# A change to a kernel

A Trainium2 kernel in Tile for eight cores. Each change is traced through the code before it is run; then its result is given, and at the end why.

## The inputs

From the reference program:

~~~python
D_MODEL = 1024
BATCH = 1
SEQ = 2048
DEPTH = 2
N_A_LAYERS = DEPTH // 2
N_B_LAYERS = DEPTH - N_A_LAYERS
CHUNK = 128
A_EXPAND = 2
A_WIDTH = A_EXPAND * D_MODEL
A_GROUPS = 16
A_GROUP_DIM = A_WIDTH // A_GROUPS
HEAD_DIM = 64
N_Q_HEADS = D_MODEL // HEAD_DIM
N_KV_HEADS = max(1, N_Q_HEADS // 8)
Q_PER_KV = N_Q_HEADS // N_KV_HEADS
B_WIDTH = N_Q_HEADS * HEAD_DIM
KV_WIDTH = N_KV_HEADS * HEAD_DIM
WINDOW = 128
ROPE_THETA = 10000.0
EPS = 1e-5
kernel_name = "yoco_gmlp_swa_sink_hybrid"
_drawn_inputs = setup_float32
def setup_float32(seed: int = 0) -> dict:
    key = jax.random.key(0)
    ks = jax.random.split(key, 20)
    f32 = jnp.float32
    nrm = lambda k, shp, sc: jax.random.normal(k, shp, f32) * sc
    return {
        "x": nrm(ks[0], (BATCH, SEQ, D_MODEL), 1.0),
        "a_norm_g": 1.0 + nrm(ks[1], (N_A_LAYERS, D_MODEL), 0.02),
        "a_w_in": nrm(ks[2], (N_A_LAYERS, D_MODEL, 3 * A_WIDTH), D_MODEL ** -0.5),
        "a_ln_g": 1.0 + nrm(ks[3], (N_A_LAYERS, A_WIDTH), 0.02),
        "a_ln_b": nrm(ks[4], (N_A_LAYERS, A_WIDTH), 0.02),
        "a_ws": nrm(ks[5], (N_A_LAYERS, A_GROUPS, CHUNK, CHUNK), 0.5 * CHUNK ** -0.5),
        "a_bs": 1.0 + nrm(ks[6], (N_A_LAYERS, A_GROUPS, CHUNK), 0.02),
        "a_w_out": nrm(ks[7], (N_A_LAYERS, A_WIDTH, D_MODEL), 0.5 * A_WIDTH ** -0.5),
        "kv_norm_g": 1.0 + nrm(ks[8], (D_MODEL,), 0.02),
        "w_kv": nrm(ks[9], (D_MODEL, 2 * KV_WIDTH), D_MODEL ** -0.5),
        "b_kv": nrm(ks[10], (2 * KV_WIDTH,), 0.02),
        "b_norm_g": 1.0 + nrm(ks[11], (N_B_LAYERS, D_MODEL), 0.02),
        "b_w_in": nrm(ks[12], (N_B_LAYERS, D_MODEL, 2 * B_WIDTH), D_MODEL ** -0.5),
        "b_bq": nrm(ks[13], (N_B_LAYERS, B_WIDTH), 0.02),
        "b_sinks": nrm(ks[14], (N_B_LAYERS, N_Q_HEADS), 1.0),
        "b_w_out": nrm(ks[15], (N_B_LAYERS, B_WIDTH, D_MODEL), B_WIDTH ** -0.5),
        "final_norm_g": 1.0 + nrm(ks[16], (D_MODEL,), 0.02),
    }
def setup_float32(seed=0):
    import zlib
    import numpy as np
    out = dict(_drawn_inputs(seed))
    spreads = {}
    factors = {'a_norm_g': 5.861,
     'a_ln_g': 8.0,
     'a_ln_b': 8.0,
     'a_bs': 8.0,
     'kv_norm_g': 8.0,
     'b_kv': 4.956,
     'b_norm_g': 8.0,
     'b_bq': 8.0,
     'b_sinks': 64.0,
     'final_norm_g': 8.179}
    for name, (base, spread) in spreads.items():
        noise = np.random.default_rng([zlib.crc32(name.encode()), seed]).standard_normal(out[name].shape)
        drawn = base * np.exp(spread * noise) if base else spread * noise
        out[name] = __import__('jax').numpy.asarray(drawn.astype(out[name].dtype))
    for name, factor in factors.items():
        out[name] = (out[name] * factor).astype(out[name].dtype)
    return out
def setup_inputs():
    return {k: jnp.asarray(v).astype(jnp.bfloat16) for k, v in setup_float32(0).items()}
~~~

## The kernel

This version passes the check below.

~~~python
import ml_dtypes
import numpy as np
from concourse import bass, mybir
from concourse.libnrt import PhysicalAddress, get_dma_mask_from_physical, logical_to_physical_core_id
BF = mybir.dt.bfloat16
F32 = mybir.dt.float32
ALU = mybir.AluOpType
ACT = mybir.ActivationFunctionType
AX = mybir.AxisListType
EPS = 1e-5
NEG = -1.0e30
def input_shard_spec():
    return {"x": (None, ("core_a", "core_b", "hbm"), None)}
def _tables():
    pos = np.arange(2048, dtype=np.float32)
    inv = (np.float32(10000.0) ** (-np.arange(0, 64, 2, dtype=np.float32) / np.float32(64))).astype(np.float32)
    ang = (pos[:, None] * inv[None, :]).astype(np.float32)
    cos, sin = np.cos(ang), np.sin(ang)
    t = np.concatenate([cos, cos, -sin, sin], axis=1).astype(np.float32)
    t = t.reshape(8, 2, 128, 128).transpose(0, 2, 1, 3).reshape(8, 128, 256)
    neg = np.zeros((8, 128, 1), np.float32)
    neg[0] = NEG / 64
    return np.ascontiguousarray(np.concatenate([t, neg], axis=2))
def _masks():
    p, f = np.arange(128)[:, None], np.arange(128)[None, :]
    mc, ml = (f >= p), (f <= p)
    m = np.concatenate([mc, ml], axis=1)
    return np.ascontiguousarray(m.astype(ml_dtypes.bfloat16))
def kernel(tc, ins, outs):
    with tc.manual_schedule(engines={mybir.EngineType.PE, mybir.EngineType.Activation, mybir.EngineType.DVE, mybir.EngineType.SP}):
        _kernel(tc, ins, outs)
def _kernel(tc, ins, outs):
    nc = tc.nc
    out = outs[0]
    table = nc.inline_tensor(_tables(), name="rope_table")
    eye_t = nc.inline_tensor(np.eye(128, dtype=ml_dtypes.bfloat16), name="eye_table")
    mask_t = nc.inline_tensor(_masks(), name="mask_table")
    with tc.tile_pool(name="const", bufs=1) as cp, tc.tile_pool(name="work", bufs=2) as wk, \
            tc.tile_pool(name="wts", bufs=13) as wp, \
            tc.tile_pool(name="ps", bufs=1, space=bass.MemoryType.PSUM) as pp:
        def bank(i, shape, dt=F32):
            return pp.tile(shape, dt, tag=f"b{i}", name=f"ps{i}")
        ident = cp.tile([128, 128], BF, name="ident")
        nc.scalar.dma_start(ident[:], eye_t[:, :])
        gla = cp.tile([8, 128], BF, name="gla")
        x = cp.tile([128, 2, 1024], BF, name="x")
        nc.sync.dma_start(x[:, 0, :], ins["x"][0, 0:128, :])
        nc.sync.dma_start(gla[:], ins["a_norm_g"][0].rearrange("(k p) -> k p", p=128))
        nc.sync.dma_start(x[:, 1, :], ins["x"][0, 128:256, :])
        wv = ins["a_w_in"][0].rearrange("(k p) n -> p k n", p=128)
        def wload(view, k0, n0, eng=nc.sync):
            t = wp.tile([128, 4, 512], BF, tag="w", name="w")
            eng.dma_start(t[:], view[:, k0:k0 + 4, n0:n0 + 512])
            return t
        def wload_rows(view, f0):
            t = wp.tile([128, 2, 1024], BF, tag="w", name="wr")
            nc.sync.dma_start(t[:], view[:, f0:f0 + 2, :])
            return t
        Wv = []
        for nb in range(2):
            Wv.append([wload(wv, k0, 2048 + nb * 512) for k0 in (0, 4)])
            if nb == 1:
                ws = cp.tile([128, 1, 2048], BF, name="ws", tag="T4a")
                nc.sync.dma_start_transpose(ws[:], ins["a_ws"][0].rearrange("g t s -> (g t) s"))
        masks = cp.tile([128, 256], BF, name="masks")
        mc4 = masks[:, 0:128].unsqueeze(1).to_broadcast([128, 4, 128])
        mc = masks[:, 0:128]
        gl = cp.tile([48, 128], BF, name="gl")
        nc.gpsimd.dma_start(gl[16:32, :], ins["a_ln_g"][0].rearrange("(k p) -> k p", p=128))
        nc.gpsimd.dma_start(gl[32:48, :], ins["a_ln_b"][0].rearrange("(k p) -> k p", p=128))
        nc.gpsimd.dma_start(gl[0:8, :], ins["b_norm_g"][0].rearrange("(k p) -> k p", p=128))
        nc.gpsimd.dma_start(gl[8:16, :], ins["kv_norm_g"][:].rearrange("(k p) -> k p", p=128))
        nc.gpsimd.dma_start(masks[:], mask_t[:, :])
        bqr = cp.tile([1, 1024], BF, name="bqr")
        nc.gpsimd.dma_start(bqr[:], ins["b_bq"][:])
        bkvr = cp.tile([1, 256], BF, name="bkvr")
        nc.gpsimd.dma_start(bkvr[:], ins["b_kv"][:].rearrange("(o n) -> o n", o=1))
        sk = cp.tile([128, 16], BF, name="sk")
        nc.gpsimd.dma_start(sk[:], ins["b_sinks"][0].partition_broadcast(128))
        tab = cp.tile([128, 257], F32, name="tab")
        pid = nc.gpsimd.partition_id()
        nc.gpsimd.dma_start(tab[:], table[bass.ds(pid, 1), :, :].rearrange("o p n -> (o p) n"))
        mhalf = cp.tile([128, 1], F32, name="mhalf")
        nc.vector.memset(mhalf[:], -0.5)
        ones = cp.tile([128, 512], BF, name="ones")
        nc.vector.memset(ones[:], 1.0)
        ones_f = cp.tile([128, 128], F32, name="ones_f")
        nc.vector.memset(ones_f[:], 1.0)
        warm = bank(7, [128, 512])
        act_table = cp.tile([128, 1], F32, name="act_table")
        nc.scalar.activation(act_table[:], mhalf[:], ACT.Silu)
        for _ in range(5):
            nc.tensor.matmul(warm[:], ones[:, 0:128], ones[:], start=True, stop=True)
        def pow_rs(dst, src, scale):
            t = wk.tile([128, 1], F32, tag="pw", name="pw")
            nc.vector.tensor_scalar(t[:], src, scale, EPS, ALU.mult, ALU.add)
            nc.gpsimd.tensor_tensor(dst, t[:], mhalf[:], ALU.pow)
        ga_ps = bank(6, [128, 8], BF)
        nc.tensor.transpose(ga_ps[:], gla[:], ident[0:8, 0:8])
        ag = cp.tile([128, 8], F32, name="ag")
        nc.vector.tensor_copy(ag[:], ga_ps[:])
        ident_f = cp.tile([128, 128], F32, name="ident_f")
        xT = cp.tile([128, 8, 256], BF, name="xT", tag="T4d")
        rx = cp.tile([128, 2], F32, name="rx")
        ssx = [wk.tile([128, 1], F32, tag="ss", name="ss") for c in range(2)]
        for c in range(2):
            junk = wk.tile([128, 1024], BF, tag="junk", name="junk", bufs=1)
            nc.scalar.activation(junk[:], x[:, c, :], ACT.Square, accum_out=ssx[c][:])
            for hh in range(2):
                tp = bank(c * 2 + hh, [128, 4, 128], BF)
                for k in range(4):
                    kk = hh * 4 + k
                    nc.tensor.transpose(tp[:, k, :], x[:, c, kk * 128:(kk + 1) * 128], ident[:])
                nc.vector.tensor_tensor(xT[:, hh * 4:hh * 4 + 4, c * 128:(c + 1) * 128], tp[:], ag[:, hh * 4:hh * 4 + 4].unsqueeze(2).to_broadcast([128, 4, 128]), ALU.mult)
        Wv += [[wload(wv, k0, 2048 + nb * 512, nc.scalar) for k0 in (0, 4)] for nb in (2, 3)]
        Wu, Wg = [], []
        for nb in range(4):
            Wg.append([wload(wv, k0, 4096 + nb * 512) for k0 in (0, 4)])
            Wu.append([wload(wv, k0, nb * 512) for k0 in (0, 4)])
            if nb == 0:
                bsb = cp.tile([128, 16, 128], BF, name="bsb", tag="gath1")
                nc.sync.dma_start(bsb[:].rearrange("p g t -> p (g t)"), ins["a_bs"][0].rearrange("g t -> (g t)").partition_broadcast(128))
        wov = ins["a_w_out"][0].rearrange("(k p) n -> p k n", p=128)
        Wo = [wload_rows(wov, f) for f in range(0, 16, 2)]
        wkv = cp.tile([128, 8, 256], BF, name="wkv")
        nc.sync.dma_start(wkv[:], ins["w_kv"][:].rearrange("(k p) n -> p k n", p=128))
        fg = cp.tile([128, 1024], BF, name="fg")
        nc.sync.dma_start(fg[:], ins["final_norm_g"][:].partition_broadcast(128))
        wbv = ins["b_w_in"][0].rearrange("(k p) n -> p k n", p=128)
        Wbq = [[wload(wbv, k0, nb * 512) for k0 in (0, 4)] for nb in range(2)]
        Wbg = [[wload(wbv, k0, 1024 + nb * 512) for k0 in (0, 4)] for nb in range(2)]
        wbo = ins["b_w_out"][0].rearrange("(k p) n -> p k n", p=128)
        Wbo = [wload_rows(wbo, f) for f in range(0, 8, 2)]
        vraw_ = cp.tile([128, 2, 2048], F32, name="vraw", tag="T16")
        vraw = [vraw_[:, c, :] for c in range(2)]
        vst = [cp.tile([128, 4, 6], F32, name=f"vst{c}") for c in range(2)]
        vh_ = cp.tile([128, 2, 2048], BF, name="vh", tag="T8b")
        vh = [vh_[:, c, :] for c in range(2)]
        wsT = cp.tile([128, 16, 128], BF, name="wsT", tag="T4b")
        Cc = cp.tile([128, 16, 128], F32, name="Cc", tag="T8a")
        rx2 = cp.tile([128, 2], F32, name="rx2")
        rb = cp.tile([128, 256], F32, name="rb")
        gt = cp.tile([128, 48], F32, name="gt")
        gt32 = cp.tile([128, 16], F32, name="gt32")
        def vblock(nb):
            pss = [bank(4 + c if nb == 0 else nb * 2 % 4 + c, [128, 512]) for c in range(2)]
            for kh in ((0, 8),) if nb else ((0, 4), (4, 8)):
                for c in range(2):
                    for k in range(*kh):
                        nc.tensor.matmul(pss[c][:], xT[:, k, c * 128:(c + 1) * 128], Wv[nb][k // 4][:, k % 4, :], start=(k == 0), stop=(k == 7))
            for c in range(2):
                nc.scalar.copy(vraw[c][:, nb * 512:(nb + 1) * 512], pss[c][:])
                nc.vector.bn_stats(vst[c][:, nb, :], pss[c][:])
        vblock(0)
        for c in range(2):
            pow_rs(rx[:, c:c + 1], ssx[c][:], 1.0 / 1024)
        nc.vector.tensor_copy(ident_f[:], ident[:])
        nc.vector.tensor_tensor(rx2[:], rx[:], rx[:], ALU.mult)
        dgs = []
        for c in range(2):
            dg = wk.tile([128, 128], F32, tag="dg", name="dg")
            nc.vector.tensor_scalar(dg[:], ident_f[:], rx[:, c:c + 1], None, ALU.mult)
            dgs.append(dg)
        vblock(1)
        rb_ps = bank(7, [128, 256])
        for c in range(2):
            nc.tensor.matmul(rb_ps[:, c * 128:(c + 1) * 128], ones_f[:], dgs[c][:], start=True, stop=True)
        nc.scalar.copy(rb[:], rb_ps[:])
        gt_ps = bank(6, [128, 48], BF)
        nc.tensor.transpose(gt_ps[:], gl[:], ident[0:48, 0:48])
        nc.vector.tensor_copy(gt[:], gt_ps[:])
        lng, lnb = gt[:, 16:32], gt[:, 32:48]
        nc.vector.tensor_scalar(gt32[:], gt[:, 0:16], 32.0, None, ALU.mult)
        bg, kvg = gt32[:, 0:8], gt32[:, 8:16]
        nc.vector.tensor_tensor(wsT[:], ws[:].rearrange("p o (g t) -> p (o g) t", g=16), mc.unsqueeze(1).to_broadcast([128, 16, 128]), ALU.mult)
        vblock(2)
        rss = {}
        def cc_mm(q):
            rs = bank(4 + q, [128, 4, 128])
            nc.tensor.matmul(rs[:].rearrange("p a b -> p (a b)"), ones[:, 0:128], wsT[:, q * 4:q * 4 + 4, :].rearrange("p a b -> p (a b)"), start=True, stop=True)
            rss[q] = rs
        def make_cc(q):
            for g in range(4):
                gi = q * 4 + g
                nc.scalar.activation(Cc[:, gi, :], rss[q][:, g, :], ACT.Copy, scale=lnb[:, gi:gi + 1])
            sl_ = slice(q * 4, q * 4 + 4)
            nc.gpsimd.tensor_tensor(Cc[:, sl_, :], Cc[:, sl_, :], bsb[:, sl_, :], ALU.add)
        vblock(3)
        for q in range(4):
            cc_mm(q)
        mv = cp.tile([128, 2, 2], F32, name="mv")
        for c in range(2):
            nc.vector.bn_aggr(mv[:, c, :], vst[c][:].rearrange("p a b -> p (a b)"))
        sv_ = cp.tile([128, 2], F32, name="sv_")
        nc.vector.tensor_tensor(sv_[:], mv[:, :, 1], rx2[:], ALU.mult)
        nc.vector.tensor_scalar(sv_[:], sv_[:], EPS, None, ALU.add)
        rv = cp.tile([128, 2], F32, name="rv")
        nc.gpsimd.tensor_tensor(rv[:], sv_[:], mhalf[:].to_broadcast([128, 2]), ALU.pow)
        sc_ = cp.tile([128, 2], F32, name="sc_")
        nm = cp.tile([128, 1], F32, name="nm")
        def make_vh():
            nc.vector.tensor_tensor(sc_[:], rv[:], rx[:], ALU.mult)
            nc.vector.tensor_scalar(nm[:], mv[:, 1, 0:1], sc_[:, 1:2], -1.0, ALU.mult, ALU.mult)
            nc.vector.tensor_scalar(vh[0][:], vraw[0][:], mv[:, 0, 0:1], sc_[:, 0:1], ALU.subtract, ALU.mult)
            nc.scalar.activation(vh[1][:], vraw[1][:], ACT.Identity, bias=nm[:], scale=sc_[:, 1:2])
        yT = cp.tile([128, 16, 256], BF, name="yT", tag="T8c")
        uss = {}
        LAG = 3
        for i in range(16 + LAG):
            if i < 16:
                nb, co = i // 4, (i % 4) * 128
                ps_u, ps_g = bank(i % 2, [128, 256]), bank(2 + i % 2, [128, 256])
                for k in range(8):
                    nc.tensor.matmul(ps_g[:], Wg[nb][k // 4][:, k % 4, co:co + 128], xT[:, k, :], start=(k == 0), stop=(k == 7))
                for k in range(8):
                    nc.tensor.matmul(ps_u[:], Wu[nb][k // 4][:, k % 4, co:co + 128], xT[:, k, :], start=(k == 0), stop=(k == 7))
                gs = wk.tile([128, 256], F32, tag="gs", name="gs")
                nc.vector.tensor_tensor(gs[:], ps_g[:], rb[:], ALU.mult)
                sl = wk.tile([128, 256], F32, tag="sl", name="sl")
                nc.scalar.activation(sl[:], gs[:], ACT.Silu)
                us = wk.tile([128, 256], F32, tag="us", name="us", bufs=4)
                nc.vector.tensor_tensor(us[:], ps_u[:], sl[:], ALU.mult)
                uss[i] = us
                if i == 0:
                    make_vh()
                if i < 4:
                    make_cc(i)
            m = i - LAG
            if m >= 0:
                ps_s = bank(4 + m % 4, [128, 256])
                for c in range(2):
                    nc.tensor.matmul(ps_s[:, c * 128:(c + 1) * 128], vh[c][:, m * 128:(m + 1) * 128], wsT[:, m, :], start=True, stop=True)
                s2 = wk.tile([128, 2, 128], F32, tag="s2", name="s2")
                nc.vector.scalar_tensor_tensor(s2[:], ps_s[:].rearrange("p (c t) -> p c t", c=2), lng[:, m:m + 1], Cc[:, m, :].unsqueeze(1).to_broadcast([128, 2, 128]), ALU.mult, ALU.add)
                s3 = wk.tile([128, 256], F32, tag="s3", name="s3", bufs=2)
                nc.gpsimd.tensor_tensor(s3[:], uss[m][:], rb[:], ALU.mult)
                nc.vector.tensor_tensor(yT[:, m, :], s2[:].rearrange("p c t -> p (c t)"), s3[:], ALU.mult)
        nc.scalar.activation(act_table[:], mhalf[:], ACT.Exp)
        mli = cp.tile([128, 128], mybir.dt.int32, name="mli")
        nc.vector.tensor_copy(mli[:], masks[:, 128:256])
        skn = cp.tile([128, 16], F32, name="skn")
        for n in range(2):
            for hf in range(2):
                nc.vector.tensor_scalar(skn[:, n * 8 + hf * 4:n * 8 + hf * 4 + 4], sk[:, n * 8:n * 8 + 8].rearrange("p (j h) -> p h j", h=2)[:, hf, :], -1.0, None, ALU.mult)
        khalo = [cp.tile([128, 256], BF, name=f"khalo{hf}") for hf in range(2)]
        for hf in range(2):
            rows = slice(64 - hf * 64, 128 - hf * 64)
            nc.vector.tensor_scalar(khalo[hf][rows, :], ones[rows, 0:256], tab[rows, 256:257], None, ALU.mult)
        fg32 = cp.tile([128, 1024], F32, name="fg32", tag="T4e")
        hres = [cp.tile([128, 1024], F32, name=f"hres{c}") for c in range(2)]
        hsp = cp.tile([128, 4, 1024], BF, name="hsp", tag="T8b")
        hhi, hlo = [hsp[:, c, :] for c in range(2)], [hsp[:, 2 + c, :] for c in range(2)]
        hTk_ = cp.tile([128, 2, 8, 128], BF, name="hTk", tag="T4a")
        hTb_ = cp.tile([128, 2, 8, 128], BF, name="hTb", tag="T4b")
        hTk, hTb = [hTk_[:, c] for c in range(2)], [hTb_[:, c] for c in range(2)]
        def rnorm32_part(n, ps, base, hr):
            ss = wk.tile([128, 1], F32, tag=f"ss{n}", name="ss")
            sl_ = slice(n * 512, n * 512 + 512)
            nc.vector.tensor_tensor(hr[:, sl_], ps[:], base[:, sl_], ALU.add)
            junk = wk.tile([128, 512], BF, tag="junk2", name="junk2")
            nc.scalar.activation(junk[:], hr[:, sl_], ACT.Square, accum_out=ss[:])
            return ss
        def rnorm32_end(dst, s_):
            t = wk.tile([128, 1], F32, tag="pw", name="pw")
            nc.vector.tensor_scalar(t[:], s_[0][:], s_[1][:], 1024 * EPS, ALU.add, ALU.add)
            nc.gpsimd.tensor_tensor(dst, t[:], mhalf[:], ALU.pow)
        def wa_mm(c, pss, f0, f1):
            for f in range(f0, f1):
                for n in range(2):
                    nc.tensor.matmul(pss[n][:], yT[:, f, c * 128:(c + 1) * 128], Wo[f // 2][:, f % 2, n * 512:(n + 1) * 512], start=(f == 0), stop=(f == 15))
        rhs_ = {}
        def hchain_a(c, pss):
            rhs_[c] = wk.tile([128, 1], F32, tag="rh", name="r")
            rnorm32_end(rhs_[c][:], [rnorm32_part(n, pss[n], x[:, c, :], hres[c]) for n in range(2)])
        def hchain_b(c):
            r = rhs_[c]
            for n in range(2):
                sl_ = slice(n * 512, n * 512 + 512)
                nc.scalar.activation(hhi[c][:, sl_], hres[c][:, sl_], ACT.Copy, scale=r[:])
                nc.vector.scalar_tensor_tensor(hlo[c][:, sl_], hres[c][:, sl_], r[:], hhi[c][:, sl_], ALU.mult, ALU.subtract)
        def transpose_h_pe(c):
            tps = []
            for q in range(2):
                tp = bank(q, [128, 4, 128])
                for k in range(4):
                    kk = (q * 4 + k) * 128
                    nc.tensor.matmul(tp[:, k, :], hhi[c][:, kk:kk + 128], ident[:], start=True, stop=False)
                    nc.tensor.matmul(tp[:, k, :], hlo[c][:, kk:kk + 128], ident[:], start=False, stop=True)
                tps.append(tp)
            return tps
        def hT_dve(dst, gn, tps, c, q):
            sl_ = slice(q * 4, q * 4 + 4)
            nc.vector.tensor_tensor(dst[c][:, sl_, :], tps[q][:], gn[:, sl_].unsqueeze(2).to_broadcast([128, 4, 128]), ALU.mult)
        def hTk_act(tps, c, q):
            for k in range(4):
                nc.scalar.activation(hTk[c][:, q * 4 + k, :], tps[q][:, k, :], ACT.Copy, scale=kvg[:, q * 4 + k:q * 4 + k + 1])
        kvb = [cp.tile([128, 384], BF, name=f"kvb{i}") for i in range(3)]
        def rope(dst_a, dst_b, ps, n, c):
            cosb = tab[:, c * 128:c * 128 + 64].unsqueeze(1).to_broadcast([128, n, 64])
            p3 = ps.rearrange("p (h d) -> p h d", d=64)
            b3 = dst_b.rearrange("p (h d) -> p h d", d=64)
            nc.vector.tensor_tensor(dst_a.rearrange("p (h d) -> p h d", d=64), p3, cosb, ALU.mult)
            for hf in range(2):
                s_ = tab[:, c * 128 + 64 + hf * 32:c * 128 + 96 + hf * 32].unsqueeze(1).to_broadcast([128, n, 32])
                nc.vector.tensor_tensor(b3[:, :, hf * 32:hf * 32 + 32], p3[:, :, (1 - hf) * 32:(2 - hf) * 32], s_, ALU.mult)
        krs = {}
        vf = [cp.tile([128, 128], F32, name=f"vf{c}") for c in range(2)]
        vd = [cp.tile([128, 128], BF, name=f"vd{c}") for c in range(2)]
        def v_diff(c):
            nc.gpsimd.tensor_tensor(vd[c][:], vf[c][:], kvb[c][:, 256:384], ALU.subtract)
        def kv_mm(c):
            ps = bank(2, [128, 256])
            for k in range(8):
                nc.tensor.matmul(ps[:], hTk[c][:, k, :], wkv[:, k, :], start=(k == 0), stop=False)
            nc.tensor.matmul(ps[:], ones[0:1, 0:128], bkvr[:], start=False, stop=True)
            nc.scalar.copy(kvb[1 + c][:, 256:384], ps[:, 128:256])
            nc.scalar.copy(vf[c][:], ps[:, 128:256])
            krs[c] = ps
        def k_rope(c):
            ps = krs[c]
            ra = wk.tile([128, 128], F32, tag="ka", name="ra")
            rb_ = wk.tile([128, 128], F32, tag="kb", name="rb_")
            rope(ra[:], rb_[:], ps[:, 0:128], 2, c)
            kr = wk.tile([128, 2, 2, 64], BF, tag="kr", name="kr")
            for d in range(2):
                nc.vector.tensor_tensor(kr[:, :, d, :], ra[:].rearrange("p (h d) -> p h d", d=64), rb_[:].rearrange("p (h d) -> p h d", d=64), ALU.add)
            krs[c] = kr
        def k_tr(c):
            tp = bank(3, [128, 2, 128], BF)
            for h in range(2):
                nc.tensor.transpose(tp[:, h, :], krs[c][:, h, :, :].rearrange("p a b -> p (a b)"), ident[:])
            nc.scalar.copy(kvb[1 + c][:, 0:256], tp[:].rearrange("p a b -> p (a b)"))
        sg_ = cp.tile([128, 2, 1024], F32, name="sg", tag="T8a")
        sg = [sg_[:, c] for c in range(2)]
        gps = {}
        def gate_parts(c, n):
            ps = bank(6 + n, [128, 512])
            gps[c, n] = ps
            for k in range(8):
                yield nc.tensor.matmul(ps[:], hTb[c][:, k, :], Wbg[n][k // 4][:, k % 4, :], start=(k == 0), stop=(k == 7))
            if (c, n) != (0, 1):
                gate_tanh(c, n)
        def gate_tanh(c, n):
            nc.scalar.activation(sg[c][:, n * 512:(n + 1) * 512], gps[c, n][:], ACT.Tanh, scale=0.5)
        def gate_end(c, n):
            sl_ = slice(n * 512, n * 512 + 512)
            nc.vector.scalar_tensor_tensor(sg[c][:, sl_], sg[c][:, sl_], 1.0, gps[c, n][:], ALU.add, ALU.mult)
        qT_ = cp.tile([128, 4, 4, 128], BF, name="qT", tag="T4c")
        qT = [[qT_[:, 2 * c + n] for n in range(2)] for c in range(2)]
        qrs = {}
        def q_parts(c, n, bk):
            ps = bank(bk, [128, 512])
            qrs[c, n] = ps
            for k in range(8):
                yield nc.tensor.matmul(ps[:], hTb[c][:, k, :], Wbq[n][k // 4][:, k % 4, :], start=(k == 0), stop=False)
            yield nc.tensor.matmul(ps[:], ones[0:1, 0:128], bqr[:, n * 512:(n + 1) * 512], start=False, stop=True)
        def q_mm(*args):
            for _ in q_parts(*args):
                pass
        def q_rope(c, n):
            ps = qrs[c, n]
            a = wk.tile([128, 512], F32, tag="qa", name="qa")
            b = wk.tile([128, 512], F32, tag="qb", name="qb")
            rope(a[:], b[:], ps[:], 8, c)
            qr = wk.tile([128, 512], BF, tag="qr", name="qr")
            nc.gpsimd.tensor_tensor(qr[:], a[:], b[:], ALU.add)
            qrs[c, n] = qr
        def q_tr(c, n, bk, evac=nc.scalar.copy):
            tp = bank(bk, [128, 4, 128], BF)
            for j in range(4):
                nc.tensor.transpose(tp[:, j, :], qrs[c, n][:, j * 128:(j + 1) * 128], ident[:])
            if c == 1:
                evac(qT[c][n][:], tp[:])
            else:
                for hf in range(2):
                    rows = slice(hf * 64, hf * 64 + 64)
                    evac(qT0[hf][n][rows], tp[rows])
        yy = cp.tile([128, 4, 1024], BF, name="yy", tag="T8c")
        yB = [yy[:, c] for c in range(2)]
        qT0 = [qT[0], [yy[:, 2, n * 512:(n + 1) * 512].rearrange("p (j t) -> p j t", j=4) for n in range(2)]]
        nc.gpsimd.memset(qT_[64:128, 0:2], 1.0)
        nc.gpsimd.memset(yy[0:64, 2], 1.0)
        units = [(c, n, hf) for c in (1, 0) for n in range(2) for hf in range(2)]
        st = {}
        def hs(t, n, hf):
            return t[:, n * 512:(n + 1) * 512].rearrange("p (j h d) -> p h j d", h=2, d=64)[:, hf, :, :]
        def scores(u):
            c, n, hf = units[u]
            prev, cur = kvb[c], kvb[c + 1]
            rows = slice(hf * 64, hf * 64 + 64)
            b0 = u % 2 * 2
            pps, cps = bank(b0, [128, 4, 128]), bank(b0 + 1, [128, 4, 128])
            for j in range(4):
                if c == 0:
                    nc.tensor.matmul(pps[:, j, :], qT0[hf][n][:, j, :], khalo[hf][:, n * 128:(n + 1) * 128], start=True, stop=True)
                else:
                    nc.tensor.matmul(pps[:, j, :], qT[c][n][rows, j, :], prev[rows, n * 128:(n + 1) * 128], start=True, stop=True)
            qc = qT[1][n] if c else qT0[hf][n]
            for j in range(4):
                nc.tensor.matmul(cps[:, j, :], qc[rows, j, :], cur[rows, n * 128:(n + 1) * 128], start=True, stop=True)
            st[u] = dict(pps=pps, cps=cps)
        def select(u):
            s = st[u]
            nc.vector.copy_predicated(s["pps"][:], mli[:].unsqueeze(1).to_broadcast([128, 4, 128]), s["cps"][:])
        def rowmax(u):
            s = st[u]
            s["mx"] = wk.tile([128, 4], F32, tag="mx", name="mx")
            nc.vector.reduce_max(s["mx"][:], s["pps"][:], AX.X)
        def negmax(u):
            c, n, hf = units[u]
            s = st[u]
            s0 = n * 8 + hf * 4
            nb = wk.tile([128, 4], F32, tag="nb", name="nb")
            nc.vector.scalar_tensor_tensor(nb[:], s["mx"][:], -0.125, skn[:, s0:s0 + 4], ALU.mult, ALU.min)
            es = wk.tile([128, 4], F32, tag="es", name="es")
            nc.gpsimd.tensor_tensor(es[:], nb[:], skn[:, s0:s0 + 4], ALU.subtract)
            s["nb"], s["es"] = nb, es
        def exps(u):
            c, n, hf = units[u]
            s = st[u]
            P = wk.tile([128, 4, 128], BF, tag="P", name="P")
            dn = wk.tile([128, 4], F32, tag="dn", name="dn")
            for j in range(4):
                nc.scalar.activation(P[:, j, :], s["pps"][:, j, :], ACT.Exp, bias=s["nb"][:, j:j + 1], scale=0.125, accum_out=dn[:, j:j + 1])
            nc.scalar.activation(s["es"][:], s["es"][:], ACT.Exp)
            den = wk.tile([128, 4], F32, tag="den", name="den")
            nc.gpsimd.tensor_tensor(den[:], dn[:], s["es"][:], ALU.add)
            s["P"], s["den"] = P, den
        def p_tr(u, bk=4, evac=nc.scalar.copy):
            c, n, hf = units[u]
            s = st[u]
            tp = bank(bk, [128, 4, 128], BF)
            for j in range(4):
                nc.tensor.transpose(tp[:, j, :], s["P"][:, j, :], ident[:])
            pr = wk.tile([128, 4, 128], BF, tag="pr", name="pr")
            evac(pr[:], tp[:])
            s["pr"] = pr
        def recip(u):
            c, n, hf = units[u]
            s = st[u]
            den = s["den"]
            nc.vector.reciprocal(den[:], den[:])
            sd = wk.tile([128, 4, 64], F32, tag="sd", name="sd")
            nc.gpsimd.tensor_tensor(sd[:], hs(sg[c], n, hf), den[:].unsqueeze(2).to_broadcast([128, 4, 64]), ALU.mult)
            s["sd"] = sd
        def pmask(u):
            s = st[u]
            pr = s["pr"]
            pTc = wk.tile([128, 4, 128], BF, tag="pTc", name="pTc")
            nc.vector.tensor_tensor(pTc[:], pr[:], mc4, ALU.mult)
            s["pTc"] = pTc
        def pv(u, bk=5):
            c, n, hf = units[u]
            s = st[u]
            vp = kvb[c][:, 256 + n * 64:256 + n * 64 + 64]
            vc = vd[c][:, n * 64:n * 64 + 64]
            o = bank(bk, [128, 4, 64])
            for j in range(4):
                nc.tensor.matmul(o[:, j, :], s["pr"][:, j, :], vp, start=True, stop=False)
                nc.tensor.matmul(o[:, j, :], s["pTc"][:, j, :], vc, start=False, stop=True)
            s["o"] = o
        def y_out(u):
            c, n, hf = units[u]
            s = st[u]
            nc.vector.scalar_tensor_tensor(hs(yB[c], n, hf), s["o"][:], 0.5, s["sd"][:], ALU.mult, ALU.mult)
        yBT = [yy[:, 2 + c].rearrange("p (k r) -> p k r", k=8) for c in range(2)]
        fo_ = cp.tile([128, 2, 1024], BF, name="fo", tag="T4d")
        fo = [fo_[:, c] for c in range(2)]
        def y_tr(c, ns, bk, evac=nc.scalar.copy):
            tp = bank(bk, [128, 4 * len(ns), 128], BF)
            for k in range(4 * len(ns)):
                kk = (ns[0] * 4 + k) * 128
                nc.tensor.transpose(tp[:, k, :], yB[c][:, kk:kk + 128], ident[:])
            evac(yBT[c][:, ns[0] * 4:ns[0] * 4 + 4 * len(ns), :], tp[:])
        def wb_parts(c, n, ps, k0, k1):
            for k in range(k0, k1):
                yield nc.tensor.matmul(ps[:], yBT[c][:, k, :], Wbo[k // 2][:, k % 2, n * 512:(n + 1) * 512], start=(k == 0), stop=(k == 7))
        def wb_mm(*args):
            for _ in wb_parts(*args):
                pass
        fin = {}
        def final_part(c, i, ps, lo, w):
            if i == 0:
                fin[c] = [wk.tile([128, 1024], F32, tag="h2", name="h2", bufs=1), wk.tile([128, 1], F32, tag="rh", name="r"), []]
            h2, r, sums = fin[c]
            nc.vector.tensor_tensor(h2[:, lo:lo + w], ps, hres[c][:, lo:lo + w], ALU.add)
        def final_sq(c, i, lo, w, dve=False):
            h2, r, sums = fin[c]
            ss = wk.tile([128, 1], F32, tag=f"ss{i}", name="ss")
            junk = wk.tile([128, 512], BF, tag="junk2", name="junk2")
            if dve:
                nc.vector.scalar_tensor_tensor(junk[:, 0:w], h2[:, lo:lo + w], 1.0, h2[:, lo:lo + w], ALU.mult, ALU.mult, accum_out=ss[:])
            else:
                nc.scalar.activation(junk[:, 0:w], h2[:, lo:lo + w], ACT.Square, accum_out=ss[:])
            sums.append(ss)
        def final_eps(c):
            s0 = fin[c][2][0]
            nc.vector.tensor_scalar(s0[:], s0[:], 1024 * EPS, None, ALU.add)
        def final_r(c):
            h2, r, sums = fin[c]
            if len(sums) == 2:
                rnorm32_end(r[:], sums)
            else:
                t = wk.tile([128, 1], F32, tag="pw", name="pw")
                nc.vector.tensor_scalar(t[:], sums[2][:], sums[1][:], sums[0][:], ALU.add, ALU.add)
                nc.gpsimd.tensor_tensor(r[:], t[:], mhalf[:], ALU.pow)
        h2gs = {}
        def final_gain(c):
            h2g = wk.tile([128, 512], F32, tag="h2g", name="h2g", bufs=1)
            nc.gpsimd.tensor_tensor(h2g[:], fin[c][0][:, 0:512], fg32[:, 0:512], ALU.mult)
            h2gs[c] = h2g
        def final_b(c):
            h2, r, _ = fin[c]
            if c in h2gs:
                nc.scalar.activation(fo[c][:, 0:512], h2gs[c][:], ACT.Copy, scale=r[:])
            for n in range(1 if c in h2gs else 0, 2):
                sl_ = slice(n * 512, n * 512 + 512)
                nc.vector.scalar_tensor_tensor(fo[c][:, sl_], h2[:, sl_], r[:], fg32[:, sl_], ALU.mult, ALU.mult)
        gath = [cp.tile([128, 8, 1024], BF, name=f"gath{c}", tag=["T16", "gath1"][c]) for c in range(2)]
        with tc.collective(replica_groups=[list(range(8))], shared_outs=[kvb[0][:], gath[0][:], gath[1][:]], sems=10) as cc:
            def send_halo():
                for arm in tc.SwitchCoreId([mybir.EngineType.Pool], n=512):
                    rank = arm.logical % 8
                    nxt = logical_to_physical_core_id(arm.logical - rank + (rank + 1) % 8, arm.node_id_4)
                    pa = PhysicalAddress.from_phys(nxt, node_id=arm.node_id_4)
                    mask = get_dma_mask_from_physical(arm.pa.phys, nxt)
                    cc.remote_dma(kvb[0][:], kvb[2][:], remote_sem=cc.sems[0], pid=pa.pnc, routing_id=pa.rid, dma_engine_mask=mask)
                    prv = logical_to_physical_core_id(arm.logical - rank + (rank + 7) % 8, arm.node_id_4)
                    cc.wait_inc(cc.sems[0], bin(get_dma_mask_from_physical(prv, arm.pa.phys)).count("1"), acquire=[kvb[0][:]])
            def store(c, parts, local):
                for arm in tc.SwitchCoreId([mybir.EngineType.Pool, mybir.EngineType.SP], n=512):
                    rank = arm.logical % 8
                    dstc = logical_to_physical_core_id(arm.logical - rank, arm.node_id_4)
                    if rank == 0:
                        nc.sync.dma_start(out[0, c * 128:(c + 1) * 128, :], fo[c][:])
                        tot = 0
                        for r in range(1, 8):
                            sp = logical_to_physical_core_id(arm.logical + r, arm.node_id_4)
                            tot += bin(get_dma_mask_from_physical(sp, dstc)).count("1")
                        dv = out[0].rearrange("(r c p) n -> c p r n", r=8, c=2)[c]
                        for s, n0, n1 in parts:
                            cc.wait_inc(cc.sems[s], tot, acquire=[gath[c][:, :, n0:n1]])
                            nc.sync.dma_start(dv[:, 1:8, n0:n1], gath[c][:, 1:8, n0:n1])
                    else:
                        pa = PhysicalAddress.from_phys(dstc, node_id=arm.node_id_4)
                        mask = get_dma_mask_from_physical(arm.pa.phys, dstc)
                        for s, n0, n1 in parts:
                            cc.remote_dma(gath[c][:, rank, n0:n1], fo[c][:, n0:n1], remote_sem=cc.sems[s], pid=pa.pnc, routing_id=pa.rid, dma_engine_mask=mask, local_sem=local)
                        if c == 0:
                            cc.wait_inc(local, 8 * bin(mask).count("1"), acquire_for_writing=[fo_[:]], block_collective=True)
            def ps2(b0):
                return [bank(b0 + n, [128, 512]) for n in range(2)]
            p1 = [bank(0, [128, 512]), bank(2, [128, 512])]
            wa_mm(1, p1, 0, 16)
            nc.scalar.activation(fg32[:], fg[:], ACT.Copy, scale=32.0)
            hchain_a(1, p1)
            hchain_b(1)
            p0 = ps2(4)
            wa_mm(0, p0, 0, 13)
            tps = transpose_h_pe(1)
            for q in range(2):
                hT_dve(hTb, bg, tps, 1, q)
                hTk_act(tps, 1, q)
            wa_mm(0, p0, 13, 16)
            hchain_a(0, p0)
            q_mm(1, 0, 6)
            q_rope(1, 0)
            kv_mm(1)
            hchain_b(0)
            k_rope(1)
            q_mm(1, 1, 5)
            tps = transpose_h_pe(0)
            hT_dve(hTk, kvg, tps, 0, 0)
            hTk_act(tps, 0, 1)
            q_rope(1, 1)
            q_tr(1, 0, 4)
            k_tr(1)
            send_halo()
            queue = [gate_parts(1, 0), gate_parts(1, 1), q_parts(0, 0, 6), q_parts(0, 1, 4), gate_parts(0, 0), gate_parts(0, 1)]
            def fill(count):
                for _ in range(count):
                    while queue:
                        try:
                            next(queue[0])
                            break
                        except StopIteration:
                            queue.pop(0)
            def fill_end():
                for _ in queue.pop(0):
                    pass
            fill(4)
            kv_mm(0)
            hT_dve(hTb, bg, tps, 0, 0)
            k_rope(0)
            hT_dve(hTb, bg, tps, 0, 1)
            v_diff(1)
            v_diff(0)
            fill_end()
            fill(4)
            k_tr(0)
            gate_end(1, 0)
            fill(2)
            scores(0)
            scores(1)
            select(0)
            select(1)
            rowmax(0)
            negmax(0)
            rowmax(1)
            negmax(1)
            fill_end()
            q_tr(1, 1, 5)
            exps(0)
            exps(1)
            fill_end()
            gate_end(1, 1)
            q_rope(0, 0)
            wbp = {}
            def wb1(n, k0):
                if k0 == 0:
                    wbp[1, n] = bank(6 if n == 0 else 1, [128, 512])
                wb_mm(1, n, wbp[1, n], k0, k0 + 4)
            V = nc.vector.tensor_copy
            for a in range(2, 7):
                if a == 2:
                    fill(2)
                scores(a)
                p_tr(a - 2, {2: 5, 3: 7}.get(a, 4))
                if a == 6:
                    wb1(0, 0)
                if a == 5:
                    fill(1)
                    y_tr(1, (0,), 6)
                if a >= 3:
                    pv(a - 3)
                select(a)
                recip(a - 2)
                rowmax(a)
                if a >= 3:
                    y_out(a - 3)
                negmax(a)
                pmask(a - 2)
                exps(a)
                if a == 2:
                    fill_end()
                    for hf in range(2):
                        rows = slice(hf * 64, hf * 64 + 64)
                        nc.gpsimd.tensor_copy(khalo[hf][rows, :], kvb[0][rows, 0:256])
                    q_tr(0, 0, 5, V)
                elif a == 3:
                    fill_end()
                    q_rope(0, 1)
                elif a == 4:
                    fill(6)
                    q_tr(0, 1, 5)
                    gate_end(0, 0)
                elif a == 5:
                    fill_end()
            scores(7)
            gate_tanh(0, 1)
            select(7)
            y_tr(1, (1,), 4, V)
            p_tr(5, 5)
            rowmax(7)
            negmax(7)
            exps(7)
            pv(4, 4)
            recip(5)
            gate_end(0, 1)
            p_tr(6, 0, V)
            wb1(0, 4)
            y_out(4)
            pmask(5)
            pmask(6)
            recip(6)
            wb1(1, 0)
            p_tr(7)
            pv(5)
            recip(7)
            final_part(1, 0, wbp[1, 0][:], 0, 512)
            final_sq(1, 0, 0, 512)
            y_out(5)
            wb1(1, 4)
            y_tr(0, (0,), 5)
            pv(6, 3)
            pmask(7)
            final_part(1, 1, wbp[1, 1][:], 512, 512)
            final_sq(1, 1, 512, 512, True)
            final_r(1)
            pv(7, 2)
            y_out(6)
            wbp[0] = [bank(0, [128, 512]), bank(1, [128, 256]), bank(4, [128, 256])]
            def wb_quarter(q, k0, k1):
                ps = wbp[0][1 + q][:]
                for k in range(k0, k1):
                    nc.tensor.matmul(ps, yBT[0][:, k, :], Wbo[k // 2][:, k % 2, 512 + q * 256:768 + q * 256], start=(k == 0), stop=(k == 7))
                return ps
            wb_mm(0, 0, wbp[0][0], 0, 4)
            y_out(7)
            final_b(1)
            y_tr(0, (1,), 3)
            for q in range(2):
                wb_quarter(q, 0, 4)
            store(1, [(1 + q, q * 256, q * 256 + 256) for q in range(4)], cc.sems[9])
            wb_mm(0, 0, wbp[0][0], 4, 8)
            final_part(0, 0, wbp[0][0][:], 0, 512)
            final_sq(0, 0, 0, 512)
            final_gain(0)
            for q in range(2):
                final_part(0, 1 + q, wb_quarter(q, 4, 8), 512 + q * 256, 256)
                if q == 1:
                    final_eps(0)
                final_sq(0, 1 + q, 512 + q * 256, 256, q == 1)
            final_r(0)
            final_b(0)
            store(0, [(5 + q, q * 256, q * 256 + 256) for q in range(4)], cc.sems[9])
~~~

## The check

Each version is built for the chip and then run in the instruction-level simulator with its race detector on. The run must end, and the outputs must be finite and agree with the reference within bounds. A version can fail by a data race, a semaphore race, a deadlock, NaN or inf, wrong values, a read of memory that it has not written, or a refusal by the build. The simulator fills memory that was never written with NaN and refuses most reads of bytes that still belong to an earlier tile. Tile gives a tile its slot at its first write; tiles of one tag take their slots in the order in which the code first writes them, while other ready work may be reordered; a deadlock over slots is found when the kernel is built.

## Change 1, to the kernel above

~~~diff
--- before.py
+++ after.py
@@ -479,31 +479,26 @@
             for _ in wb_parts(*args):
                 pass
         fin = {}
+        h2_ = cp.tile([128, 1025], F32, name="h2")
+        nc.gpsimd.memset(h2_[:, 1024:1025], (1024 * EPS) ** 0.5)
         def final_part(c, i, ps, lo, w):
             if i == 0:
-                fin[c] = [wk.tile([128, 1024], F32, tag="h2", name="h2", bufs=1), wk.tile([128, 1], F32, tag="rh", name="r"), []]
+                fin[c] = [h2_, wk.tile([128, 1], F32, tag="rh", name="r"), []]
             h2, r, sums = fin[c]
             nc.vector.tensor_tensor(h2[:, lo:lo + w], ps, hres[c][:, lo:lo + w], ALU.add)
         def final_sq(c, i, lo, w, dve=False):
             h2, r, sums = fin[c]
             ss = wk.tile([128, 1], F32, tag=f"ss{i}", name="ss")
-            junk = wk.tile([128, 512], BF, tag="junk2", name="junk2")
+            junk = wk.tile([128, 768], BF, tag="junk3", name="junk3")
             if dve:
+                w += 1
                 nc.vector.scalar_tensor_tensor(junk[:, 0:w], h2[:, lo:lo + w], 1.0, h2[:, lo:lo + w], ALU.mult, ALU.mult, accum_out=ss[:])
             else:
                 nc.scalar.activation(junk[:, 0:w], h2[:, lo:lo + w], ACT.Square, accum_out=ss[:])
             sums.append(ss)
-        def final_eps(c):
-            s0 = fin[c][2][0]
-            nc.vector.tensor_scalar(s0[:], s0[:], 1024 * EPS, None, ALU.add)
         def final_r(c):
             h2, r, sums = fin[c]
-            if len(sums) == 2:
-                rnorm32_end(r[:], sums)
-            else:
-                t = wk.tile([128, 1], F32, tag="pw", name="pw")
-                nc.vector.tensor_scalar(t[:], sums[2][:], sums[1][:], sums[0][:], ALU.add, ALU.add)
-                nc.gpsimd.tensor_tensor(r[:], t[:], mhalf[:], ALU.pow)
+            nc.gpsimd.tensor_scalar(r[:], sums[1][:], sums[0][:], -0.5, ALU.add, ALU.pow)
         h2gs = {}
         def final_gain(c):
             h2g = wk.tile([128, 512], F32, tag="h2g", name="h2g", bufs=1)
@@ -684,6 +679,7 @@
             y_tr(0, (0,), 5)
             pv(6, 3)
             pmask(7)
+            final_gain(1)
             final_part(1, 1, wbp[1, 1][:], 512, 512)
             final_sq(1, 1, 512, 512, True)
             final_r(1)
@@ -704,13 +700,11 @@
             store(1, [(1 + q, q * 256, q * 256 + 256) for q in range(4)], cc.sems[9])
             wb_mm(0, 0, wbp[0][0], 4, 8)
             final_part(0, 0, wbp[0][0][:], 0, 512)
-            final_sq(0, 0, 0, 512)
             final_gain(0)
-            for q in range(2):
-                final_part(0, 1 + q, wb_quarter(q, 4, 8), 512 + q * 256, 256)
-                if q == 1:
-                    final_eps(0)
-                final_sq(0, 1 + q, 512 + q * 256, 256, q == 1)
+            final_part(0, 1, wb_quarter(0, 4, 8), 512, 256)
+            final_sq(0, 0, 0, 768)
+            final_part(0, 2, wb_quarter(1, 4, 8), 768, 256)
+            final_sq(0, 1, 768, 256, True)
             final_r(0)
             final_b(0)
             store(0, [(5 + q, q * 256, q * 256 + 256) for q in range(4)], cc.sems[9])
~~~

### Trace

1. Hunks in order.
 - `h2_`: a new `cp` tile [128,1025] F32. A Pool memset fills column 1024 with `(1024 * EPS) ** 0.5`.
 - `final_part`: `fin[c]` holds `h2_` for both c, in place of a `wk` tile of tag `h2`, bufs=1.
 - `final_sq`: scratch becomes tag `junk3` [128,768] BF, and the DVE form adds one column.
 - `final_eps` is deleted. `final_r` becomes one Pool `tensor_scalar` with add and pow, on `sums[1]` and `sums[0]`.
 - `final_gain(1)` is added before the second half of chunk 1, on tag `h2g`, bufs=1.
 - The tail of chunk 0 is unrolled. One ACT square covers 0:768 and one DVE square covers 768:1025. PSUM banks 0, 1 and 4 are still read, and tag `ss2` disappears.

2. Who writes each byte of `h2_` before it is read? For c=1, `final_part(1, 0, ..., 0, 512)` and `final_part(1, 1, ..., 512, 512)` write 0:1024. For c=0 the ranges are 0:512, 512:768 and 768:1024. Column 1024 is written only by the memset, which comes before every use in the code. The DVE reads are 512:1025 (lo=512, w=513) and 768:1025 (lo=768, w=257). Both end exactly at the tile's width of 1025, so nothing is out of bounds or unwritten. No `final_part` touches column 1024, so it keeps its value for chunk 0.

3. Does the extra column give the right epsilon? Its square is 1024·1e-5 = 0.01024, the constant the deleted `final_eps` added. It enters once per chunk, because each chunk has exactly one call with `dve` True. For c=1, `sums[0]` covers 0:512 and `sums[1]` covers 512:1024 plus epsilon. For c=0 the split is 0:768, and 768:1024 plus epsilon. In `final_r` the result is (sums[1]+sums[0])^-0.5, and `fg32` carries the factor 32. That gives 1/sqrt(mean+eps) as before. The `len(sums)` branch is gone, and both lists now have length two.

4. Is `nc.gpsimd.tensor_scalar(r[:], sums[1][:], sums[0][:], -0.5, ALU.add, ALU.pow)` legal? All tensors are [128,1] F32 in SBUF, so the rule that GpSimd cannot touch PSUM is not met. The argument order is that of `nc.vector.tensor_scalar(nm[:], mv[:, 1, 0:1], sc_[:, 1:2], -1.0, ...)`: a pointer first, an immediate second. Pow already runs on Pool through `tensor_tensor`. The Trainium skill does not say whether a Pool `tensor_scalar` takes pow, so some doubt stays on this operand form. Each Q7 core reads only its own partitions here. The inputs come from ACT and DVE accumulator outputs on tracked tiles, so Tile supplies the waits.

5. One shared `h2_` replaces a tile of tag `h2`, bufs=1: can chunk 0 overwrite chunk 1 early? The readers of chunk 1's data are `final_sq(1,0)` on ACT, `final_sq(1,1)` on DVE, `final_gain(1)` on Pool, and `final_b(1)` on DVE for columns 512:1024. All stand in the code before `final_part(0, 0, wbp[0][0][:], 0, 512)`. Tile records the write-after-read on the tile, so the DVE write waits for ACT and Pool. Pool is outside `manual_schedule`, but reordering there cannot break a recorded dependence. No race follows.

6. `final_gain(1)`: is its input ready, and does its slot free? It reads `h2_[:, 0:512]`, written by `final_part(1, 0, ...)` earlier in the code, and `fg32`, written by ACT right after `wa_mm(1, p1, 0, 16)`. `h2g` has one slot. The first tile's last reader is the ACT Copy in `final_b(1)`. The second tile is first written by `final_gain(0)`, after `final_b(1)` and after `store(1, ...)`. That ACT Copy needs `r`, from the two sums, from the `wb1` matmuls. None of those needs chunk 0's gain, so there is no cycle.

7. `final_b(1)` now takes the branch `if c in h2gs`. ACT writes fo[1] columns 0:512, and the loop starts at n=1, so DVE writes 512:1024. All 1024 columns are covered. `store(1, ...)` reads all of `fo[1]` on rank 0 and four 256-wide slices on the other ranks, each after its writer by tracked dependence. The semaphores 1 to 8 and `cc.sems[9]`, their counts and the masks are unchanged. ACT's next instruction, the evacuation in `y_tr(0, (1,), 3)`, waits behind the Copy, but the Copy depends only on work already issued.

8. Slot order of small tags. `junk3` has two slots and four uses in code order: ACT, DVE, ACT, DVE. The largest widths are 513 and 768, within 768. `ss0` and `ss1` each serve two `rnorm32_part` tiles, then two final tiles. By the third use the first has been consumed by `rnorm32_end`. `rh` rotates as before. No deadlock over slots appears.

9. PSUM in the tail. `wb_quarter(0, 4, 8)` finishes bank 1 and `wb_quarter(1, 4, 8)` finishes bank 4, in the same PE order as the removed loop. `final_part(0, 1, ...)` reads bank 1 and `final_part(0, 2, ...)` reads bank 4. The ACT square over 0:768 reads only SBUF. No accumulation group changed.

10. Does it still fit in SBUF? The size table of the Trainium skill's SBUF page leaves 224−16, about 208 KiB, or about 212,800 bytes per partition. With 32-byte padding:
 - `cp`, shared 4 KiB and 8 KiB tags: T4a to T4e 20,480; T8a to T8c 24,576.
 - `cp`, large: T16 16,384; gath1 16,384; x 4,096; wkv 4,096; hres 8,192; fg 2,048; bqr 2,048.
 - `cp`, middle: kvb 2,304; tab 1,056; ones, rb, khalo and vf 4×1,024 = 4,096; ident, gla, gl 768; masks, bkvr, ones_f, ident_f, mli, vd 3,072.
 - `cp`, small: vst 192, gt 192, gt32 64, skn 64, and eleven 32-byte tiles 352, in all 864.
 - These give 110,464. `h2_` adds 4,128, making 114,592.
 - `wts`: 13×4,096 = 53,248.
 - `wk`: junk, junk2, h2g, gs, sl, s2, s3, qr, P, pr, sd, pTc at 2,048 each = 24,576; us, qa, qb 12,288; dg, ka, kb, kr 4,096; pw, ss, ss0, ss1, rh and five softmax tags 640; junk3 3,072. Total 44,672.
 The sum is 212,512, which leaves about 300 bytes. It fits on this count, with a thin margin against any small reserve that is not printed.

11. Other operand rules. The DVE square has two SBUF inputs that are the same access from partition 0, so the quadrant hazard does not arise. The odd count of 513 is an ordinary length. Outputs are BF scratch with an F32 accumulator, as the removed form had.

12. Weighing. No fault follows from the printed lines. The riskiest new access is the reuse of `h2_` across chunks, closed by all chunk 1 readers standing before `final_part(0, 0, ...)`. What remains is a possible build refusal, either for the margin of about 300 bytes or for the Pool add/pow form. The forecast is that it passes.

Verdict before the run: it passes the check (chance of passing: 81 in 100).

### Result

The version was refused by the build.

~~~text
AssertionError: tensor_scalar on nc.gpsimd: op0=add and op1=pow must each be one of bypass, add, subtract, mult, max, min, is_equal, is_gt, is_ge, is_le, is_lt, the Pool engine's TENSOR_SCALAR op set (neuron-cc: NCC_IXCG966 "Instruction engine check failed (Pool)"; a bit-vector op pair is a Vector-engine-only form there, NCC_IBIR766). not_equal and the bit-vector ops run on nc.vector.tensor_scalar; divide, pow, mod and abs_max on neither engine's tensor_scalar
~~~

## Trying a fix

The message refuses one instruction: the Pool `tensor_scalar` with op0=add and op1=pow. Add is in the listed Pool set; pow is not, and the message rules it out of `tensor_scalar` on both engines. The only such line is the new one in `final_r`; step 4 left this form as a doubt. The other printed `tensor_scalar` calls run on `nc.vector` with add, subtract and mult. A repair must supply the same (sums[1]+sums[0])^-0.5 through accepted forms. `rnorm32_end` and `pow_rs` already take pow by Pool `tensor_tensor` with `mhalf`. Moving the line to DVE would leave pow refused. A Pool `tensor_tensor` add into a `pw` tile, then that pow, keeps the whole step on Pool and keeps epsilon in column 1024.

~~~diff
--- before.py
+++ after.py
@@ -499,5 +499,7 @@
         def final_r(c):
             h2, r, sums = fin[c]
-            nc.gpsimd.tensor_scalar(r[:], sums[1][:], sums[0][:], -0.5, ALU.add, ALU.pow)
+            t = wk.tile([128, 1], F32, tag="pw", name="pw")
+            nc.gpsimd.tensor_tensor(t[:], sums[1][:], sums[0][:], ALU.add)
+            nc.gpsimd.tensor_tensor(r[:], t[:], mhalf[:], ALU.pow)
         h2gs = {}
         def final_gain(c):
~~~

Both Pool instructions use operand forms already built in this kernel, on [128,1] F32 tiles in SBUF. Each core reads only partitions it wrote, and Tile tracks `t`. The `pw` tag already has its two slots, so the total of step 10 stays 212,512 bytes. Epsilon enters once per chunk. The remaining risk is the margin of about 300 bytes, which this refusal may have hidden; otherwise it should pass. Chance of passing: 86 in 100.

The patched version passed the check.

The run confirms that the split add and pow pass every part of the check, and that SBUF holds the patched version (not run on a chip). The patch cures the fault; it gives up only the single fused instruction. A DVE add into `t` is another place to mend. "Each core reads only partitions it wrote" holds for `t` alone: ACT and DVE write `sums`, and DVE writes `mhalf`.

## Why change 1 failed

The deciding rule comes from the build's message: each of the two operations of a Pool `tensor_scalar` must belong to that instruction's own set. Shapes, values, slots and ordering play no part. Before the change, `final_r` was protected because the power was a separate Pool `tensor_tensor` whose exponent was the tensor `mhalf`; its additions ran on `nc.vector.tensor_scalar`, but add is in the Pool set too. The patch restores the separate power, so it cures the fault.

On a chip. The build refuses this version, so no program exists and nothing reaches a chip.

The trace in hindsight. Step 4 went wrong. It quoted the deciding line and asked whether it was legal, then leaned on "Pow already runs on Pool through `tensor_tensor`" and on the argument order of `nc.vector.tensor_scalar(nm[:], ...)`. The first is a different instruction, and the second is on another engine with `mult` twice. Neither shows that Pool's `tensor_scalar` takes `pow`. The step noted "some doubt", yet step 12 put it beside the space margin and forecast a pass.

The printed kernel gave a warning: every `ALU.pow` in it is an `nc.gpsimd.tensor_tensor`, and `pow_rs` and `rnorm32_end` do their scalar arithmetic in `nc.vector.tensor_scalar` first. `mhalf` is kept as a tensor of -0.5 to supply the exponent. That pattern raises strong suspicion; the exact operation set appears only in the message.

A recount of step 10 gives 212,512 bytes and about 300 left, as stated. The patched version adds only another use of the existing tag `pw`, and its pass shows that the allocation fits. Steps 3 and 10 hold.

To carry over. When a change fuses operations into a Pool `tensor_scalar`, check both operations against that instruction's own set: `pow` is accepted in Pool's `tensor_tensor` here but refused in `tensor_scalar`, on the Vector engine as well as on Pool.
